# A change to a kernel

A Trainium2 kernel in raw Bass. Each change is traced through the code before it is run; then its result is given, and at the end why.

## The inputs

From the reference program:

~~~python
D_MODEL = 1024
BATCH = 1
SEQ = 1024
DEPTH = 1
N_META = 16
RWKV_HEADS = 8
HEAD_SIZE = 64
RWKV_WIDTH = RWKV_HEADS * HEAD_SIZE
CONV_GROUPS = 8
CONV_WIDTH = D_MODEL // 2
CONV_K = 3
DECAY_LORA = 64
AAA_LORA = 64
GATE_LORA = 128
N_EXPERTS = 32
TOP_K = 4
D_FF = D_MODEL
SWIGLU_ALPHA = 1.702
SWIGLU_LIMIT = 7.0
MOE_BLOCK = 128
NORM_EPS = 1e-5
LNX_EPS = 64e-5
IN_COLS = 3 * RWKV_WIDTH + 3 * CONV_WIDTH + 2 * D_MODEL
kernel_name = "hybrid_rwkv7_shortconv_moe_block"
_drawn_inputs = setup_inputs
def setup_inputs(seed: int = 0) -> dict:
    key = jax.random.key(seed)
    ks = iter(jax.random.split(key, 48))
    f32 = jnp.float32
    R, C, D = RWKV_WIDTH, CONV_WIDTH, D_MODEL
    def nrm(shape, scale):
        return scale * jax.random.normal(next(ks), shape, f32)
    def uni(shape):
        return jax.random.uniform(next(ks), shape, f32, 0.2, 0.8)
    n = jnp.arange(R, dtype=f32) / (R - 1)
    w0_base = (-6.5 + 5.0 * n ** 0.85)[None, :]
    return {
        "x": nrm((BATCH, SEQ, D), 1.0),
        "meta_tokens": nrm((N_META, D), 1.0),
        "ln1_g": 1.0 + nrm((DEPTH, D), 0.01),
        "w_in": nrm((DEPTH, D, IN_COLS), D ** -0.5),
        "mu_r": uni((DEPTH, R)),
        "mu_k": uni((DEPTH, R)),
        "mu_v": uni((DEPTH, R)),
        "mu_w": uni((DEPTH, D)),
        "mu_a": uni((DEPTH, D)),
        "mu_g": uni((DEPTH, D)),
        "w0": w0_base + nrm((DEPTH, R), 0.1),
        "w_w1": nrm((DEPTH, D, DECAY_LORA), D ** -0.5),
        "w_w2": nrm((DEPTH, DECAY_LORA, R), 0.1 * DECAY_LORA ** -0.5),
        "a0": nrm((DEPTH, R), 0.1),
        "w_a1": nrm((DEPTH, D, AAA_LORA), D ** -0.5),
        "w_a2": nrm((DEPTH, AAA_LORA, R), AAA_LORA ** -0.5),
        "w_g1": nrm((DEPTH, D, GATE_LORA), D ** -0.5),
        "w_g2": nrm((DEPTH, GATE_LORA, R), GATE_LORA ** -0.5),
        "k_k": 0.85 + nrm((DEPTH, R), 0.05),
        "k_a": 1.0 + nrm((DEPTH, R), 0.05),
        "r_k": nrm((DEPTH, R), 0.1),
        "lnx_g": 1.0 + nrm((DEPTH, R), 0.01),
        "lnx_b": nrm((DEPTH, R), 0.01),
        "w_o_rwkv": nrm((DEPTH, R, D), R ** -0.5),
        "conv_w": nrm((DEPTH, CONV_K, C), CONV_K ** -0.5),
        "w_o_conv": nrm((DEPTH, C, D), C ** -0.5),
        "w_o": nrm((DEPTH, D, D), D ** -0.5),
        "ln2_g": 1.0 + nrm((DEPTH, D), 0.01),
        "w_router": nrm((DEPTH, D, N_EXPERTS), D ** -0.5),
        "b_router": nrm((DEPTH, N_EXPERTS), 0.01),
        "w_e_gate": nrm((DEPTH, N_EXPERTS, D, D_FF), D ** -0.5),
        "b_e_gate": nrm((DEPTH, N_EXPERTS, D_FF), 0.01),
        "w_e_up": nrm((DEPTH, N_EXPERTS, D, D_FF), D ** -0.5),
        "b_e_up": nrm((DEPTH, N_EXPERTS, D_FF), 0.01),
        "w_e_down": nrm((DEPTH, N_EXPERTS, D_FF, D), D_FF ** -0.5),
        "b_e_down": nrm((DEPTH, N_EXPERTS, D), 0.01),
        "lnf_g": 1.0 + nrm((D,), 0.01),
    }
def setup_inputs(seed=0):
    import zlib
    import numpy as np
    out = dict(_drawn_inputs(seed))
    spreads = {}
    factors = {'mu_w': 8.0,
     'w_w1': 6.143,
     'w_w2': 4.264,
     'lnx_g': 13.944,
     'lnx_b': 13.353,
     'b_e_gate': 23.103,
     'b_e_up': 29.151,
     'b_e_down': 53.166,
     'lnf_g': 154.469,
     'ln2_g': 3.18,
     'b_router': 2.936}
    for name, (base, spread) in spreads.items():
        noise = np.random.default_rng([zlib.crc32(name.encode()), seed]).standard_normal(out[name].shape)
        drawn = base * np.exp(spread * noise) if base else spread * noise
        out[name] = jnp.asarray(drawn.astype(out[name].dtype))
    for name, factor in factors.items():
        out[name] = (out[name] * factor).astype(out[name].dtype)
    return out
~~~

## The kernel

This version passes the check below. Parts that the changes do not touch are left out, as marked.

~~~python
from contextlib import ExitStack
import concourse.bass as bass
from concourse import mybir
class Plan:
    def __init__(self, nc, at):
        self.nc, self.at = nc, at
    def __call__(self, name, shape, dt=mybir.dt.float32):
        size = 4
        for n in shape[1:]:
            size *= n
        t = self.nc.alloc_sbuf_tensor_at(name, shape, dt, offset=self.at)
        self.at += (size + 31) // 32 * 32
        return t[(slice(None),) * len(shape)]
def mixing_program(nc, ctx, a, bank, keep, shared):
    f32 = mybir.dt.float32
    f32r = mybir.dt.float32r
    u32 = mybir.dt.uint32
    ALU = mybir.AluOpType
    ACT = mybir.ActivationFunctionType
    AX = mybir.AxisListType
    D = 1024
    META = 16
    TOK = 1040
    NT = 10
    TP = TOK // NT
# ... lines 26 to 31 left out
    NU = 2 * NT
# ... lines 33 to 37 left out
    def sem(name):
        return ctx.enter_context(nc.semaphore(name))
# ... lines 40 to 52 left out
    X = wk("X", [TP, NU, 128])
# ... lines 54 to 56 left out
    S = wk("S", [128, NT + 1, HS])
# ... lines 58 to 82 left out
    vrows = s0("vrows", [84, 128])
# ... lines 84 to 104 left out
    ring = com("ring", [128, 3, KT, 128])
# ... lines 106 to 132 left out
    shared.update(mT=mT, wo_t=wo_t, after_wo=wk.at + 4 * KT * D)
    VEC = {}
    at = 0
    for name, n in (('mu_w', 8), ('mu_a', 8), ('mu_g', 8), ('ln1_g', 8), ('mu_r', 4), ('mu_k', 4), ('mu_v', 4), ('w0', 4),
                    ('a0', 4), ('k_k', 4), ('k_a', 4), ('r_k', 4), ('lnx_g', 4), ('lnx_b', 4), ('conv_w', 12)):
        VEC[name] = at
# ... lines 139 to 148 left out
    PE_J += [('xa', g) for g in range(3)] + [('X', 0, b) for b in range(NB)]
    STEPS = [(l, b) for l in range(1, LEVELS) for b in range(NB)]
    for i in range(len(STEPS) + 2):
        if i < len(STEPS):
            PE_J.append(('P',) + STEPS[i])
        if 1 <= i <= len(STEPS):
            PE_J.append(('D',) + STEPS[i - 1])
        if i >= 2 and STEPS[i - 2][0] < LEVELS - 1:
            PE_J.append(('X',) + STEPS[i - 2])
# ... lines 158 to 168 left out
    DVE_J = (['k_d', 'k', 'kkr'] + [('cs', c) for c in range(NT)]
             + ['csx', 'km', 'kmod', 'nmax', 'nrec', 'kk', 'at', 'ba', 'bh', 'kh', 'pc', 'r_d', 'r', 'rkb', 'rt', 'v_d', 'v']
# ... lines 171 to 180 left out
    class Order:
        def __init__(self, sem, labels):
            self.sem, self.labels, self.next = sem, {x: i for i, x in enumerate(labels)}, 0
            assert len(self.labels) == len(labels)
        def done(self, eng, label, j, passed=None):
            eng.wait_ge(self.sem, j * len(self.labels) + self.labels[label] + 1)
            if passed is not None:
                eng.sem_inc(passed, 1)
        def mark(self, ins, label):
            assert self.labels[label] == self.next, label
# ... lines 191 to 196 left out
    vec_in = sem("vec_in")
# ... lines 198 to 225 left out
    pool_passed = sem("pool_passed")
# ... lines 227 to 239 left out
        return w[:, bass.ds(c0, n)].rearrange("(k p) c -> p k c", p=128)
    def x_tile(t):
        if t == 0:
# ... lines 243 to 256 stand in the diff
        sp.dma_start(lraw[:, :, 0:64], cols(a['w_w1'], 0, 64)).then_inc(lora_in, 16)
        sp.dma_start(lraw[:, :, 64:128], cols(a['w_a1'], 0, 64)).then_inc(lora_in, 16)
        sp.dma_start(lraw[:, :, 128:256], cols(a['w_g1'], 0, 128)).then_inc(lora_in, 16)
# ... lines 260 to 266 left out
        with sp.Fori(0, NJ - 1) as j:
            sp.wait_ge(k_ps, j * NCH + NCH)
            sp.sem_inc(sp_passed, 1)
# ... lines 270 to 278 left out
        with sp.Fori(0, NJ - 1) as j:
            for i in range(3):
                sp.wait_ge(conv_ps, j * 12 + 4 * i + 4)
                sp.sem_inc(sp_passed, 1)
                load(i, (j + 1) * 128 + RW * (3 + i))
        def load_gate(d, into, arrived, i):
            if i < 2:
                sp.dma_start(into[:, i, :, :], cols(w_in, d * 128 + 6 * RW + D * i)).then_inc(arrived[i], 16)
# ... lines 287 to 297 left out
        with sp.Fori(0, KT // 2 - 1) as dd:
            for s, (into, arrived) in enumerate(((ring, ring_in), (ring2, ring2_in))):
                sp.wait_ge(gate_ps, dd * 8 + 4 * s + 4)
                sp.sem_inc(sp_passed, 1)
# ... lines 302 to 310 left out
    def on_gpsimd(pool):
# ... lines 312 to 316 left out
        def select(out, op, base, pattern, cm, fill):
            step(nc.gpsimd.affine_select(out=out, in_=out, compare_op=op, fill=fill, base=base, pattern=pattern,
                                         channel_multiplier=cm))
# ... lines 320 to 328 left out
        for m in range(4):
            select(mask4[:, m, :], ALU.is_gt if m % 2 == 0 else ALU.is_ge, 0, [[1, TP]], -1, 0.0)
# ... lines 331 to 334 left out
        select(m0t, ALU.is_gt, 0, [[0, 64], [1, 2]], 0, 0.0)
        for l in range(1, LEVELS - 1):
# ... lines 337 to 341 left out
            select(v, ALU.is_gt, b, [[b, 128 // b], [0, b]], -1, 0.0)
            select(v, ALU.is_gt, h, [[0, 128 // b], [-1, b]], 0, 0.0)
        pool.wait_ge(vec_done, 1)
        pool.wait_ge(w2_in, 48)
        with pool.Fori(0, NJ) as j:
            pool.wait_ge(col_free, j + 1)
            pool.sem_inc(pool_passed, 1)
            pool_j.mark(nc.gpsimd.tensor_copy(vj[:, 0:10], vec[:, VEC['mu_r']:VEC['mu_r'] + 40].rearrange(
# ... lines 350 to 352 left out
            for b in range(NB):
                dve_j.done(pool, ('A', 4 * b + 3), j, pool_passed)
                part = slice(4 * b, 4 * b + 4)
                pool_j.mark(nc.gpsimd.tensor_tensor(Tm[:, part, :], AT[:, part, 0, :], m0t[:, 0:TP].unsqueeze(1).to_broadcast([TP, 4, TP]),
# ... lines 357 to 497 left out
    def on_vector(dve):
# ... lines 499 to 529 left out
        for m in range(2):
# ... lines 531 to 533 left out
            nc.vector.tensor_tensor(o1[:, m, :], o1[:, m, :], o2[:, m, 0:TOK], ALU.add).then_inc(lora_mix, 1)
# ... lines 535 to 542 left out
        with dve.Fori(0, NJ) as j:
# ... lines 544 to 554 left out
            dve_j.mark(nc.vector.tensor_scalar(kk[:, :], k_t[:, :], pj('k_k'), None, ALU.mult), 'kkr')
# ... lines 556 to 562 left out
            dve_j.mark(nc.vector.tensor_scalar(pb[:, 1, 2:], a_t[:, :], 1.0, pj('k_a'), ALU.subtract, ALU.mult), 'km')
# ... lines 564 to 613 left out
            for g in range(2):
                pe_j.done(dve, ('m', g), j)
                tt(('m', g), mxt[:, 5 * g:5 * g + 5, :], bank[2 + g][:, 0:5 * HS].rearrange("p (c n) -> p c n", n=HS),
                   id2.unsqueeze(1).to_broadcast([128, 5, HS]), ALU.add)
            for g in range(2):
                pe_j.done(dve, ('nn', g), j)
                tt(('nn', g), np_[:, 5 * g:5 * g + 5, :], bank[4 + g][:, 0:5 * HS].rearrange("p (c n) -> p c n", n=HS),
                   pc[:, 5 * g:5 * g + 5].unsqueeze(2).to_broadcast([128, 5, HS]), ALU.mult)
            dve_j.mark(nc.vector.memset(S[:, 0, :], 0.0), 'S0')
            dve_j.done(dve, ('nn', 0), j)
            dve_j.mark(nc.vector.tensor_copy(S[:, 1, :], np_[:, 0, :]), ('S', 0))
            for c in range(1, NT):
# ... lines 626 to 628 left out
                stt(('S', c), S[:, c + 1, :], bank[6][:, HS * (c % 2):HS * (c % 2 + 1)], pc[:, c:c + 1], np_[:, c, :], ALU.mult, ALU.add)
            for g in range(2):
                pe_j.done(dve, ('u', g), j)
                for h in range(2):
                    tt(('u', g, h), U.rearrange("p (c h) n -> p c h n", h=2)[:, 5 * g:5 * g + 5, h, :],
                       bank[2 + 2 * g + h][0:TP, 0:5 * HS].rearrange("p (c n) -> p c n", n=HS),
                       X.rearrange("p (c h) n -> p c h n", h=2)[:, 5 * g:5 * g + 5, h, HS:128], ALU.add)
# ... lines 636 to 638 left out
            for c in range(NCH):
                pe_j.done(dve, ('mean', c), j)
                stt(('yc', c), y_t[:, CH * c:CH * (c + 1)], bank[2 + c][:, 0:CH], -1.0 / HS, y_t[:, CH * c:CH * (c + 1)],
                    ALU.mult, ALU.add)
# ... lines 643 to 648 left out
            dve_j.mark(nc.vector.tensor_scalar(y_t[:, :], y_t[:, :], pj('lnx_g'), pj('lnx_b'), ALU.mult, ALU.add), 'yaff')
            dve_j.done(dve, 'yaff', j)
            tt('ysum', y_t[:, :], y_t[:, :], kk[:, :], ALU.add)
# ... lines 652 to 678 left out
        with dve.Fori(0, NJ) as j:
# ... lines 680 to 684 left out
            for w in range(3):
                scal = vec[:, VEC['conv_w'] + 4 * w:VEC['conv_w'] + 4 * w + 4][:, bass.ds(j, 1)]
                if w == 0:
                    ins = nc.vector.tensor_scalar(c1[:, :], cpb[:, 1, 0:TOK], scal, None, ALU.mult)
                else:
                    ins = nc.vector.scalar_tensor_tensor(out=c1[:, :], in0=cpb[:, 1, w:w + TOK], scalar=scal, in1=c1[:, :],
                                                         op0=ALU.mult, op1=ALU.add)
# ... lines 692 to 697 left out
        def gate_steps(dd, last):
            for s in range(2):
                for c in range(NCH):
# ... lines 701 to 706 left out
                    nc.vector.tensor_tensor(mT[:, bass.ds(2 * dd + s, 1), CH * c:CH * (c + 1)].rearrange("p a t -> p (a t)"),
                                            gt[:, b, 0, :], gt[:, b, 1, :], ALU.add).then_inc(gate_mul, 1)
# ... lines 709 to 712 left out
                            weights_lo(c - 1, dd * 2 + 3 * NJ + 2 + c)
        with dve.Fori(0, KT // 2 - 1) as dd:
            gate_steps(dd, False)
# ... lines 716 to 722 stand in the diff
            if t >= 2:
                pe.wait_ge(xnT_done, 2 * (t - 1))
            for k in range(KT):
# ... lines 726 to 754 left out
        with pe.Fori(0, NJ) as j:
# ... lines 756 to 806 left out
            def transpose_r(i, l, b):
# ... lines 808 to 811 left out
                pe_j.mark(ins, ('X', l, b))
# ... lines 813 to 965 left out
def experts_program(nc, ctx, a, bank, shared, out):
    f32 = mybir.dt.float32
    f32r = mybir.dt.float32r
    u32 = mybir.dt.uint32
    ALU = mybir.AluOpType
    ACT = mybir.ActivationFunctionType
    AX = mybir.AxisListType
    D = 1024
    META = 16
    TOK = 1040
    NT = 10
    TP = TOK // NT
    KT = D // 128
    E = 32
    TOPK = 4
# ... lines 981 to 983 left out
    ROWS = 128
    OV = 32
    WIDE = ROWS + OV
    MAXR = shared['rounds']
    SLOTS = shared['slots']
    MAXQ = 96
    assert MAXR < MAXQ
# ... lines 991 to 998 left out
    hn_d, h_d, slot_d, bias_d = shared['hn_d'], shared['h_d'], shared['slot_d'], shared['bias_d']
    def sem(name):
        return ctx.enter_context(nc.semaphore(name))
# ... lines 1002 to 1005 left out
    table = sb("table", [1, MAXQ + 1], u32)
    starts = sb("starts", [1, MAXQ + 1], u32)
    kind_row = sb("kind_row", [128, 3, ROWS], f32r)
    kind_ov = sb("kind_ov", [128, 3, OV])
# ... lines 1010 to 1015 stand in the diff
    g2_b = rt("g2_b", [TP, D])
    assert rt.at <= shared['after_wo'] - 4 * KT * D
    rt = Plan(nc, shared['after_wo'])
    bias_rows = rt("bias_rows", [E, 3, D])
    bias_hi = rt("bias_hi", [E, 3, D], f32r)
    bias_lo = rt("bias_lo", [E, 3, D], f32r)
    kind_f = rt("kind_f", [128, 3, ROWS])
# ... lines 1023 to 1027 left out
    top_i = rt("top_i", [TP, NT, 8], u32)
# ... lines 1029 to 1036 left out
    before = rt("before", [TP, NT + 1, E])
# ... lines 1038 to 1044 left out
    dest = rt("dest", [TP, NT * TOPK], u32)
    tok_gate = rt("tok_gate", [TP, NT * TOPK, 2], u32)
    no_slot = rt("no_slot", [99, ROWS, 2], u32)
# ... lines 1048 to 1053 stand in the diff
    single_end = rt("single_end", [TP, E])
    ended = rt("ended", [TP, 2, E])
    q_wide = rt("q_wide", [TP, 1])
# ... lines 1057 to 1064 left out
    assert rt.at <= 229344, rt.at
    raw_first = Plan(nc, raw_at)("raw_first", [128, 4, HK, HC])
    assert 4 * HK * HC <= KT * TOK
    ex = Plan(nc, sb.at)
    raw_rest = ex("raw_rest", [128, NRAW - 4, HK, HC])
    def raw_piece(j):
        s = j % NRAW
        return raw_first[:, s, :, :] if s < 4 else raw_rest[:, s - 4, :, :]
# ... lines 1073 to 1079 stand in the diff
    g_t = ex("g_t", [ROWS, HC])
    s_t = ex("s_t", [ROWS, HC])
    u_t = ex("u_t", [ROWS, HC])
    g_ov = ex("g_ov", [128, 128])
    s_ov = ex("s_ov", [128, 128])
    u_ov = ex("u_ov", [128, 128])
    a_hi = ex("a_hi", [128, KT, ROWS], f32r)
    a_lo = ex("a_lo", [128, KT, ROWS], f32r)
# ... lines 1088 to 1096 stand in the diff
    row_ov = ex("row_ov", [128, 2], u32)
    fin_junk = ex("fin_junk", [TP, D])
    gf_b = ex("gf_b", [TP, D])
    assert ex.at <= 229344, ex.at
# ... lines 1101 to 1104 left out
    pool_const = sem("pool_const")
# ... lines 1106 to 1130 left out
    bias_lo_done = sem("bias_lo_done")
    bias_out = sem("bias_out")
    kind_done = sem("kind_done")
# ... lines 1134 to 1147 left out
    alo_done = sem("alo_done")
    aov_done = sem("aov_done")
    y_read = sems("y_read", 2)
# ... lines 1151 to 1156 stand in the diff
    xT_ps = sems("xT_ps", 4)
    xhi_done = sems("xhi_done", 2)
    xlo_done = sems("xlo_done", 2)
    xov_done = sems("xov_done", 2)
    sp_passed = sem("sp_passed_e")
    pool_passed = sem("pool_passed_e")
    y_out = sems("y_out", 2)
    gf_in = sem("gf_in")
    fsq_done = sem("fsq_done")
    fstd_done = sem("fstd_done")
    frs_done = sem("frs_done")
# ... lines 1168 to 1174 stand in the diff
        if j < 8:
            return (w_gate, w_up)[j // 2 % 2], j % 2, j // 4
        return w_down, (j - 8) // 2, j % 2
    def on_sync(sp):
# ... lines 1179 to 1181 left out
        for t in range(NT):
            sp.wait_ge(hn_done, t + 1)
            sp.dma_start(hn_d[TP * t:TP * (t + 1), :], hn[:, t % 2, :]).then_inc(hn_out[t % 2], 16)
            sp.dma_start(h_d[TP * t:TP * (t + 1), :], h_all[:, t, :]).then_inc(h_out, 16)
            if t == 5:
                sp.wait_ge(bias_hi_done, 1)
                sp.dma_start(bias_rows_d[:, :, 0, :], bias_hi.bitcast(f32)).then_inc(bias_out, 16)
                sp.wait_ge(bias_lo_done, 1)
                sp.dma_start(bias_rows_d[:, :, 1, :], bias_lo.bitcast(f32)).then_inc(bias_out, 16)
        sp.wait_ge(table_done, 1)
        n_wide = sp.value_load(starts[0:1, MAXQ:MAXQ + 1], min_val=1, max_val=E)
# ... lines 1193 to 1195 left out
        sp.wait_ge(bias_out, 32)
        def load(e_reg, n, j, wide):
# ... lines 1198 to 1201 left out
            sp.sem_inc(sp_passed, 1)
# ... lines 1203 to 1211 left out
        for first, last, wide in ((0, n_wide, True), (n_wide, rounds, False)):
# ... lines 1213 to 1218 left out
        sp.wait_ge(y_out[0], rounds * 16 + 16)
        sp.sem_inc(sp_passed, 1)
        sp.wait_ge(y_out[1], n_wide * 32 + 32)
        sp.sem_inc(sp_passed, 1)
        for t in range(NT):
            sp.dma_start(h_all[:, t, :], h_d[TP * t:TP * (t + 1), :]).then_inc(tile_got[t], 16)
# ... lines 1225 to 1231 left out
        for s in range(NRAW):
            sp.wait_ge(raw_in[s], rounds * (16 * NPIECE // NRAW) + 16)
            sp.sem_inc(sp_passed, 1)
    def on_gpsimd(pool):
# ... lines 1236 to 1239 left out
        nc.gpsimd.memset(tri, 1.0).then_inc(pool_const, 1)
        pool.wait_ge(pool_const, 1)
        nc.gpsimd.affine_select(out=tri, in_=tri, compare_op=ALU.is_gt, fill=0.0, base=0,
                                pattern=[[1, TP]], channel_multiplier=-1).then_inc(pool_const, 1)
        nc.gpsimd.iota(iota_e, pattern=[[1, E]], base=0, channel_multiplier=0,
                       allow_small_or_imprecise_dtypes=True).then_inc(pool_const, 1)
        nc.gpsimd.iota(first_slot, pattern=[[SLOTS, E]], base=0, channel_multiplier=0,
# ... lines 1247 to 1268 stand in the diff
            for k in range(TOPK):
                a = t * TOPK + k
                nc.gpsimd.indirect_dma_start(out=slot_d, out_offset=bass.IndirectOffsetOnAxis(ap=dest[:, a:a + 1], axis=0),
                                             in_=tok_gate[:, a, :], in_offset=None).then_inc(scattered, 16)
        pool.wait_ge(table_done, 1)
        n_wide = pool.value_load(starts[0:1, MAXQ:MAXQ + 1], min_val=1, max_val=E)
        rounds = pool.value_load(table[0:1, MAXQ:MAXQ + 1], min_val=2, max_val=MAXR - 1)
# ... lines 1276 to 1293 stand in the diff
            if wide:
                for c in range(4):
                    pool.dma_start(next_ov[OV * c:OV * (c + 1), :], slot_d[bass.ds(start + ROWS, OV), :]).then_inc(idx_in[1], 16)
            pool.wait_ge(idx_in[0], r * 16 + 16)
            pool.sem_inc(pool_passed, 1)
            nc.gpsimd.indirect_dma_start(out=x_rows, out_offset=None, in_=hn_d,
                                         in_offset=bass.IndirectOffsetOnAxis(ap=next_t[:, 0:1], axis=0)).then_inc(rows_in[0], 16)
            if wide:
                pool.wait_ge(idx_in[1], r * 64 + 64)
                pool.sem_inc(pool_passed, 1)
                nc.gpsimd.indirect_dma_start(out=xo_rows[0:OV, :], out_offset=None, in_=hn_d,
                                             in_offset=bass.IndirectOffsetOnAxis(ap=next_ov[0:OV, 0:1], axis=0)
                                             ).then_inc(rows_in[1], 16)
        def get_biases(r):
            e = pool.value_load(table[0:1, bass.ds(r, 1)], min_val=0, max_val=E - 1)
# ... lines 1309 to 1314 stand in the diff
            with pool.Fori(first, last) as r:
# ... lines 1316 to 1328 stand in the diff
                    pool.wait_ge(slot_kept, r * 2 + 2)
                    pool.wait_ge(ov_rows, r * 2 + 2)
# ... lines 1331 to 1338 stand in the diff
                    pool.wait_ge(piece_used, r * NPIECE + 10 + NRING)
                pool.sem_inc(pool_passed, 1)
                get_biases(r + 1)
                pool.wait_ge(y_read[0], r * 2 + 4)
                pool.sem_inc(pool_passed, 1)
                nc.gpsimd.indirect_dma_start(out=h_d, out_offset=bass.IndirectOffsetOnAxis(ap=slot_t[:, 0:1], axis=0),
                                             in_=y_rows, in_offset=None, compute_op=ALU.add).then_inc(y_out[0], 16)
                if wide:
                    pool.wait_ge(y_read[1], r * 2 + 4)
                    pool.sem_inc(pool_passed, 1)
                    for n in range(2):
                        nc.gpsimd.indirect_dma_start(out=h_parts, out_offset=bass.IndirectOffsetOnAxis(ap=row_ov[:, n:n + 1], axis=0),
                                                     in_=yo_rows[:, n, :], in_offset=None, compute_op=ALU.add).then_inc(y_out[1], 16)
        pool.wait_ge(bias_got, rounds * 16 + 16)
        pool.wait_ge(rows_in[0], rounds * 16 + 16)
        pool.sem_inc(pool_passed, 1)
    def on_scalar(act):
        def gate_exp(u):
            act.wait_ge(gexp_in, u + 1)
            nc.scalar.activation(gates[:, u, :], gates[:, u, :], ACT.Exp).then_inc(gexp_done, 1)
        for t in range(NT + 1):
# ... lines 1360 to 1366 stand in the diff
                u = t - 1
                act.wait_ge(hnT_ps, u + 1)
# ... lines 1369 to 1374 left out
            if t < NT:
# ... lines 1376 to 1380 left out
                nc.scalar.activation(rstd[:, t:t + 1], ss[:, t:t + 1], ACT.Sqrt, bias=eps_t[0:TP, :], scale=1.0 / D
# ... lines 1382 to 1386 left out
        n_wide = act.value_load(starts[0:1, MAXQ:MAXQ + 1], min_val=1, max_val=E)
# ... lines 1388 to 1392 left out
        def x_hi_part(r, f, wide):
            act.wait_ge(xT_ps[f], r + 1)
# ... lines 1395 to 1397 left out
            else:
                nc.scalar.activation(x_ov[:, 4 * (f - 2):4 * (f - 2) + 4, :], tx[:, :, 0:OV], ACT.Copy).then_inc(xov_done[f - 2], 1)
# ... lines 1400 to 1411 left out
        for first, last, wide in ((0, n_wide, True), (n_wide, rounds, False)):
            with act.Fori(first, last) as r:
                for j in range(NPIECE):
# ... lines 1415 to 1420 left out
                    if j in (10, 11):
                        n = j - 10
                        if j == 10:
                            act.wait_ge(y_out[0], r * 16 + 16)
                            if wide:
                                act.wait_ge(y_out[1], r * 32 + 32)
                                act.wait_ge(slot_kept, r * 2 + 2)
                            else:
                                act.wait_ge(slot_kept, r + n_wide + 1)
                        act.wait_ge(piece_used, r * NPIECE + j + 1 + NRING)
                        nc.scalar.activation(y_rows[:, HC * n:HC * (n + 1)], y_ps[n][:, :], ACT.Copy,
                                             scale=slot_t[:, 1:2].bitcast(f32)).then_inc(y_read[0], 1)
                        if wide and j == 11:
                            act.wait_ge(ov_used, r * NPIECE + NPIECE)
                            for n in range(2):
                                nc.scalar.activation(yo_rows[:, n, :], ov_ps[n][:, 0:128], ACT.Copy,
                                                     scale=slot_ov[:, 1:2].bitcast(f32)).then_inc(y_read[1], 1)
# ... lines 1438 to 1461 left out
        for t in range(NT):
# ... lines 1463 to 1467 left out
            nc.scalar.activation(frs[:, t:t + 1], fss[:, t:t + 1], ACT.Sqrt, bias=eps_t[0:TP, :], scale=1.0 / D
                                 ).then_inc(fstd_done, 1)
    def on_vector(dve):
        steps = [0]
        def link(ins):
            steps[0] += 1
            ins.then_inc(route, 1)
            dve.wait_ge(route, steps[0])
# ... lines 1476 to 1480 left out
        def choose(u):
            dve.wait_ge(logit_ps, u + 1)
            nc.vector.tensor_tensor(lg[:, u % 2, :], bank[6 + u % 2][0:TP, 0:E], br_b, ALU.add).then_inc(lg_read, 1)
            dve.wait_ge(lg_read, u + 1)
            link(nc.vector.max(top_v[:, u, :], lg[:, u % 2, :]))
            link(nc.vector.max_index(top_i[:, u, :], top_v[:, u, :], lg[:, u % 2, :]))
# ... lines 1487 to 1493 stand in the diff
            nc.vector.tensor_tensor(before[:, u + 1, :], before[:, u, :], chosen[:, u, :], ALU.add).then_inc(chosen_done, 1)
            dve.wait_ge(chosen_done, u + 1)
        def place(u):
            dve.wait_ge(rank_ps, u + 1)
            nc.vector.tensor_tensor(rank[:, u % 2, :], bank[6 + u % 2][0:TP, E:2 * E], first_slot, ALU.add).then_inc(rank_read, 1)
            dve.wait_ge(rank_read, u + 1)
            link(nc.vector.tensor_tensor(slot_at[:, u % 2, :, :], onehot[:, u % 2, :, :],
                                         rank[:, u % 2, :].unsqueeze(1).to_broadcast([TP, TOPK, E]), ALU.mult))
            link(nc.vector.tensor_reduce(dest_f[:, u, :], slot_at[:, u % 2, :, :], axis=AX.X, op=ALU.add))
            nc.vector.tensor_copy(dest[:, TOPK * u:TOPK * (u + 1)], dest_f[:, u, :]).then_inc(dest_done, 1)
# ... lines 1504 to 1510 stand in the diff
        for t in range(NT):
            if t % 2 == 0:
                dve.wait_ge(h_in[t // 2], 48 if t == 0 else 32)
            for n in range(2):
                dve.wait_ge(wo_ps, 2 * t + n + 1)
                nc.vector.tensor_tensor(h_all[:, t, 512 * n:512 * (n + 1)], bank[2 * (t % 2) + n][0:TP, :],
                                        h_all[:, t, 512 * n:512 * (n + 1)], ALU.add).then_inc(wo_add, 1)
# ... lines 1518 to 1529 left out
            if t >= 2:
                place(t - 2)
# ... lines 1532 to 1547 stand in the diff
        link(nc.vector.memset(over, 1.0))
        link(nc.vector.tensor_tensor_scan(wide_end, over, wides, 0.0, ALU.mult, ALU.add))
        link(nc.vector.tensor_tensor_scan(single_end, over, singles, 0.0, ALU.mult, ALU.add))
        link(nc.vector.tensor_scalar(n_wide_f, wide_end[:, E - 1:E], 1.0, None, ALU.max))
        link(nc.vector.tensor_scalar(single_end, single_end, n_wide_f, None, ALU.add))
        link(nc.vector.tensor_scalar(total_f, n_wide_f, 1.0, None, ALU.add))
        link(nc.vector.tensor_tensor(total_f, total_f, single_end[:, E - 1:E], ALU.max))
        link(nc.vector.tensor_scalar(ended[:, 0, :], wide_end, iota_q, None, ALU.is_le))
        link(nc.vector.tensor_reduce(q_wide, ended[:, 0, :], axis=AX.X, op=ALU.add))
        link(nc.vector.tensor_scalar(ended[:, 1, :], single_end, iota_q, None, ALU.is_le))
        link(nc.vector.tensor_reduce(q_single, ended[:, 1, :], axis=AX.X, op=ALU.add))
        link(nc.vector.tensor_tensor(ended[:, 1, :], ended[:, 1, :], single_end, ALU.mult))
        link(nc.vector.tensor_reduce(q_first, ended[:, 1, :], axis=AX.X, op=ALU.max))
# ... lines 1561 to 1564 left out
        link(nc.vector.tensor_tensor(q_e, q_e, q_wide, ALU.add))
        link(nc.vector.tensor_tensor(q_start, iota_q, q_first, ALU.subtract))
        link(nc.vector.scalar_tensor_tensor(out=q_start, in0=q_start, scalar=float(ROWS), in1=q_kind, op0=ALU.mult, op1=ALU.mult))
        link(nc.vector.scalar_tensor_tensor(out=q_start, in0=q_e, scalar=float(SLOTS), in1=q_start, op0=ALU.mult, op1=ALU.add))
        link(nc.vector.tensor_scalar(q_out[:, 1:2], q_start, float(E * SLOTS), None, ALU.min))
        nc.vector.tensor_scalar(q_out[:, 0:1], q_e, float(E - 1), None, ALU.min).then_inc(q_done, 1)
# ... lines 1571 to 1576 left out
        n_wide = dve.value_load(starts[0:1, MAXQ:MAXQ + 1], min_val=1, max_val=E)
# ... lines 1578 to 1596 left out
        for first, last, wide in ((0, n_wide, True), (n_wide, rounds, False)):
# ... lines 1598 to 1600 left out
            with dve.Fori(first, last) as r:
                for j in range(NPIECE):
# ... lines 1603 to 1609 left out
                    if j in (3, 7):
# ... lines 1611 to 1616 left out
                        for t, (gp, up, g, s, u) in enumerate(tiles):
                            dve.wait_ge(gu_read[t], r * 4 + 2 * h + 4)
                            nc.vector.scalar_tensor_tensor(out=u, in0=u, scalar=1.0, in1=g, op0=ALU.add, op1=ALU.mult
# ... lines 1620 to 1646 left out
    def on_tensor(pe):
# ... lines 1648 to 1657 left out
        def rank_tile(u):
            pe.wait_ge(chosen_done, u + 1)
            if u == 0:
                pe.wait_ge(pool_const, 2)
# ... lines 1662 to 1700 left out
        n_wide = pe.value_load(starts[0:1, MAXQ:MAXQ + 1], min_val=1, max_val=E)
        rounds = pe.value_load(table[0:1, MAXQ:MAXQ + 1], min_val=2, max_val=MAXR - 1)
        pe.wait_ge(kind_done, 1)
        def x_part(r, f, wide):
# ... lines 1705 to 1712 left out
            ins.then_inc(xT_ps[f], 1)
# ... lines 1714 to 1745 left out
        for first, last, wide in ((0, n_wide, True), (n_wide, rounds, False)):
            with pe.Fori(first, last) as r:
# ... lines 1748 to 1780 left out
                for j in range(8, NPIECE):
# ... lines 1782 to 1791 left out
                    if j < 10:
                        pe.wait_ge(y_read[0], r * 2 + 1 + n)
                        nc.tensor.matmul(y_ps[n][:, :], kind_row[:, 2, :], bias_t[:, HC * n:HC * (n + 1)],
# ... lines 1795 to 1808 left out
            if wide:
                pe.wait_ge(aov_done, n_wide * 2 + 1)
                pe.wait_ge(y_read[1], n_wide * 2 + 2)
                for f in range(2):
                    pe.wait_ge(xov_done[f], n_wide + 1)
                pe.sem_inc(pe_passed, 1)
    return on_sync, on_gpsimd, on_scalar, on_vector, on_tensor
def program(nc, a, out):
    f32 = mybir.dt.float32
    u32 = mybir.dt.uint32
    TOK, D, E, TOPK, ROWS = 1040, 1024, 32, 4, 128
    TP, NT = 104, 10
    MAXR = (TOK * TOPK + E * (ROWS - 1)) // ROWS + 2
    with ExitStack() as ctx:
        bank = [ctx.enter_context(nc.psum_tensor(f"bank{i}", [128, 512], f32)) for i in range(8)]
        hn_d = nc.dram_tensor("hn_d", (TOK + ROWS, D), f32).ap()
        h_d = nc.dram_tensor("h_d", (TOK + ROWS, D), f32).ap()
        slots = (TOK + ROWS - 1) // ROWS * ROWS
        slot_d = nc.dram_tensor("slot_d", ((E + 1) * slots, 2), u32).ap()
        bias_d = nc.dram_tensor("bias_d", (E, 6, D), f32).ap()
        keep = Plan(nc, (nc.sbuf_base + 63) // 64 * 64)
        shared = dict(ident=keep("ident", [128, 128]), eps_t=keep("eps_t", [128, 1]))
        shared['start'] = keep.at + 256
        at_h = Plan(nc, shared['start'])
        shared['h_all'] = at_h("h_all", [TP, NT, D])
        shared['after_h'] = at_h.at
        shared['zero_out'] = ctx.enter_context(nc.semaphore("zero_out"))
        for name in ("wo_add", "gate_mul"):
            shared[name] = ctx.enter_context(nc.semaphore(name))
        shared["h_in"] = [ctx.enter_context(nc.semaphore(f"h_in{n}")) for n in range(NT // 2)]
        shared["wo_in"] = [ctx.enter_context(nc.semaphore(f"wo_in{n}")) for n in range(2)]
        empty_rows = [hn_d[TOK:TOK + ROWS, :]]
        shared.update(hn_d=hn_d, h_d=h_d, slot_d=slot_d, slots=slots, bias_d=bias_d, rounds=MAXR, empty_rows=empty_rows,
                      zeroed=16 * len(empty_rows))
        mixing = mixing_program(nc, ctx, a, bank, keep, shared)
        assert keep.at <= shared['start']
# ... lines 1845 to 1864 left out
            for part in (mixing, experts):
                part[4](pe)
# ... lines 1867 to 1872 stand in the diff
    from concourse import mybir as _mybir
# ... lines 1874 to 1881 stand in the diff
        ap = nc.dram_tensor(f"in_{name}", x.shape, _mybir.dt.from_np(x.dtype), kind="ExternalInput").ap()
        a[name] = ap if name in ('meta_tokens', 'lnf_g') else ap[0]
# ... lines 1884 to 1886 left out
    return r.results[0]["out_0"].reshape(1, 1024, 1024)
~~~

## The check

Each version is built for the chip and then run in the instruction-level simulator with its race detector on. The run must end, and the outputs must be finite and agree with the reference within bounds. A version can fail by a data race, a semaphore race, a deadlock, NaN or inf, wrong values, a read of memory that it has not written, or a refusal by the build. The simulator fills memory that was never written with NaN and refuses most reads of bytes that still belong to an earlier tile.

## Change 1, to the kernel above

~~~diff
--- before.py
+++ after.py
@@ -243,14 +243,10 @@
             return [((0, META), a['meta_tokens']), ((META, TP), a['x'][0:TP - META, :])]
         return [((0, TP), a['x'][TP * t - META:TP * (t + 1) - META, :])]
     def on_sync(sp):
+        sp.dma_start(vrows[:, :], a['vectors']).then_inc(vec_in, 16)
         for t in range(NT):
             for (p0, p1), src in x_tile(t):
                 sp.dma_start(x_in[p0:p1, t, :], src).then_inc(x_got[t], 16)
-        for name in ('mu_w', 'mu_a', 'mu_g', 'ln1_g', 'mu_r', 'mu_k', 'mu_v', 'w0', 'a0', 'k_k', 'k_a', 'r_k', 'lnx_g', 'lnx_b'):
-            n = a[name].shape[0] // 128
-            sp.dma_start(vrows[VEC[name]:VEC[name] + n, :], a[name].rearrange("(k p) -> k p", p=128)).then_inc(vec_in, 16)
-        sp.dma_start(vrows[VEC['conv_w']:VEC['conv_w'] + 12, :], a['conv_w'].rearrange("w (k p) -> (w k) p", p=128)
-                     ).then_inc(vec_in, 16)
         sp.wait_ge(dve_c, 6)
         for rows in shared['empty_rows']:
             sp.dma_start(rows, zero[0:rows.shape[0], 0:rows.shape[1]]).then_inc(zero_out, 16)
@@ -716,7 +712,7 @@
         gate_steps(KT // 2 - 1, True)
     def on_tensor(pe):
         pe.wait_ge(pool_c, 2)
-        pe.wait_ge(vec_in, 16 * 15)
+        pe.wait_ge(vec_in, 16)
         nc.tensor.transpose(bank[7][:, 0:84], vrows[:, :], ident[0:84, 0:84]).then_inc(vec_ps, 1)
         for t in range(NT):
             pe.wait_ge(xn_done, t + 1)
@@ -1010,6 +1006,7 @@
     fss = sb("fss", [TP, NT])
     frs = sb("frs", [TP, NT])
     dump = sb("dump_e", [128, 16])
+    LAST_COUNTS = (TOK - 1) // ROWS
     rt = Plan(nc, sb.at)
     hn = rt("hn", [TP, 2, D])
     junk = rt("junk_e", [TP, D])
@@ -1048,6 +1045,8 @@
     cnt = rt("cnt", [TP, E])
     over = rt("over", [TP, E])
     full = rt("full", [TP, E])
+    marks = rt("marks", [TP, E, LAST_COUNTS + 1])
+    passed = rt("passed", [TP, E, LAST_COUNTS + 1])
     wides = rt("wides", [TP, E])
     wide_end = rt("wide_end", [TP, E])
     singles = rt("singles", [TP, E])
@@ -1073,7 +1072,6 @@
     w_hi = ex("w_hi", [128, NRING, HK, HC], f32r)
     w_lo = ex("w_lo", [128, NRING, HK, HC], f32r)
     x_rows = ex("x_rows", [ROWS, D])
-    xo_rows = ex("xo_rows", [ROWS, D])
     x_hi = ex("x_hi", [128, KT, ROWS], f32r)
     x_lo = ex("x_lo", [128, KT, ROWS], f32r)
     x_ov = ex("x_ov", [128, KT, OV])
@@ -1088,9 +1086,13 @@
     a_ov = ex("a_ov", [128, KT, OV])
     y_rows = ex("y_rows", [ROWS, D])
     yo_rows = ex("yo_rows", [128, 2, 128])
+    xo_rows = ex("xo_rows", [ROWS, D])
+    assert ex.at - 4 * D >= rt.at
     bias_t = ex("bias_t", [128, D], f32r)
     next_t = ex("next_t", [ROWS, 2], u32)
     next_ov = ex("next_ov", [128, 2], u32)
+    mid_t = ex("mid_t", [ROWS, 2], u32)
+    mid_ov = ex("mid_ov", [128, 2], u32)
     slot_t = ex("slot_t", [ROWS, 2], u32)
     slot_ov = ex("slot_ov", [128, 2], u32)
     part_ov = ex("part_ov", [128, 2], u32)
@@ -1151,6 +1153,7 @@
     pe_passed = sem("pe_passed_e")
     idx_in = sems("idx_in", 2)
     slot_kept = sem("slot_kept")
+    mid_kept = sem("mid_kept")
     ov_rows = sem("ov_rows")
     rows_in = sems("rows_in", 2)
     pads_done = sem("pads_done")
@@ -1168,7 +1171,6 @@
     fin_done = sem("fin_done")
     out_done = sem("out_done")
     X_WIDE = (7, 8, 9, 10)
-    LAST_COUNTS = (TOK - 1) // ROWS
     def x_bank(f, wide):
         return ov_ps[0] if f == 1 and not wide else tx_ps
     def piece_of(j):
@@ -1247,22 +1249,34 @@
                        allow_small_or_imprecise_dtypes=True).then_inc(pool_const, 1)
         nc.gpsimd.iota(iota_q, pattern=[[0, 1]], base=0, channel_multiplier=1,
                        allow_small_or_imprecise_dtypes=True).then_inc(pool_const, 1)
+        nc.gpsimd.iota(marks, pattern=[[0, E], [ROWS, LAST_COUNTS + 1]], base=0, channel_multiplier=0,
+                       allow_small_or_imprecise_dtypes=True).then_inc(pool_const, 1)
         nc.gpsimd.memset(kind_f, 1.0).then_inc(pool_const, 1)
-        pool.wait_ge(pool_const, 6)
+        pool.wait_ge(pool_const, 7)
         nc.gpsimd.affine_select(out=kind_f, in_=kind_f, compare_op=ALU.is_ge, fill=0.0, base=0,
                                 pattern=[[-2, 3], [0, ROWS]], channel_multiplier=1).then_inc(pool_const, 1)
-        pool.wait_ge(pool_const, 7)
+        pool.wait_ge(pool_const, 8)
         nc.gpsimd.affine_select(out=kind_f, in_=kind_f, compare_op=ALU.is_ge, fill=0.0, base=1,
                                 pattern=[[2, 3], [0, ROWS]], channel_multiplier=-1).then_inc(pool_const, 1)
         nc.gpsimd.iota(no_slot, pattern=[[1, ROWS], [0, 2]], base=TOK, channel_multiplier=0).then_inc(pool_const, 1)
-        pool.wait_ge(pool_const, 9)
+        pool.wait_ge(pool_const, 10)
         nc.gpsimd.memset(no_slot[:, :, 1], 0).then_inc(pool_const, 1)
         nc.gpsimd.iota(tok_gate, pattern=[[TP, NT], [0, TOPK], [0, 2]], base=0, channel_multiplier=1).then_inc(pool_const, 1)
-        pool.wait_ge(pool_const, 10)
+        pool.wait_ge(pool_const, 11)
         rows = slot_d.rearrange("(n q s) a -> n q (s a)", q=99, s=ROWS)
         for n in range((E + 1) * SLOTS // ROWS // 99):
             pool.dma_start(rows[n], no_slot.rearrange("q s a -> q (s a)")).then_inc(no_slot_out, 16)
         pool.wait_ge(no_slot_out, 16 * ((E + 1) * SLOTS // ROWS // 99))
+        nc.gpsimd.memset(xo_rows, 0.0).then_inc(pads_done, 1)
+        nc.gpsimd.memset(bias_t.bitcast(f32), 0.0).then_inc(pads_done, 1)
+        nc.gpsimd.iota(part_ov, pattern=[[4, 2]], base=0, channel_multiplier=0).then_inc(pads_done, 1)
+        pool.wait_ge(pads_done, 3)
+        for c in range(1, 4):
+            nc.gpsimd.iota(part_ov[OV * c:OV * (c + 1), :], pattern=[[4, 2]], base=c, channel_multiplier=0).then_inc(pads_done, 1)
+        pool.wait_ge(pads_done, 6)
+        pool.dma_start(h_d[TOK:TOK + 64, :], xo_rows[OV:OV + 64, :]).then_inc(y_out[0], 16)
+        for n in range(2):
+            pool.dma_start(h_d[TOK + 64 + OV * n:TOK + 64 + OV * (n + 1), :], xo_rows[96:128, :]).then_inc(y_out[1], 16)
         for t in range(NT):
             pool.wait_ge(dest_done, t + 1)
             pool.wait_ge(gate_done, t + 1)
@@ -1276,18 +1290,6 @@
         pool.wait_ge(scattered, 16 * NT * TOPK)
         pool.wait_ge(hn_out[0], 16 * (NT // 2))
         pool.wait_ge(hn_out[1], 16 * (NT // 2))
-        pool.wait_ge(bias_out, 32)
-        pool.wait_ge(kind_done, 2)
-        nc.gpsimd.memset(xo_rows, 0.0).then_inc(pads_done, 1)
-        nc.gpsimd.memset(bias_t.bitcast(f32), 0.0).then_inc(pads_done, 1)
-        nc.gpsimd.iota(part_ov, pattern=[[4, 2]], base=0, channel_multiplier=0).then_inc(pads_done, 1)
-        pool.wait_ge(pads_done, 3)
-        for c in range(1, 4):
-            nc.gpsimd.iota(part_ov[OV * c:OV * (c + 1), :], pattern=[[4, 2]], base=c, channel_multiplier=0).then_inc(pads_done, 1)
-        pool.wait_ge(pads_done, 6)
-        pool.dma_start(h_d[TOK:TOK + 64, :], xo_rows[OV:OV + 64, :]).then_inc(y_out[0], 16)
-        for n in range(2):
-            pool.dma_start(h_d[TOK + 64 + OV * n:TOK + 64 + OV * (n + 1), :], xo_rows[96:128, :]).then_inc(y_out[1], 16)
         def gather(r, wide):
             start = pool.value_load(starts[0:1, bass.ds(r, 1)], min_val=0, max_val=E * SLOTS)
             pool.dma_start(next_t, slot_d[bass.ds(start, ROWS), :]).then_inc(idx_in[0], 16)
@@ -1309,6 +1311,7 @@
             pool.dma_start(bias_t[0:6, :], bias_d[bass.ds(e, 1), :, :].rearrange("a n c -> (a n) c")).then_inc(bias_got, 16)
         h_parts = h_d.rearrange("t (m x) -> (t m) x", x=128)
         gather(0, True)
+        pool.wait_ge(bias_out, 32)
         get_biases(0)
         pool.wait_ge(h_out, 16 * NT)
         for first, last, wide in ((0, n_wide, True), (n_wide, rounds, False)):
@@ -1316,13 +1319,22 @@
                 pool.wait_ge(rows_in[0], r * 16 + 16)
                 if wide:
                     pool.wait_ge(rows_in[1], r * 16 + 16)
+                nc.gpsimd.tensor_copy(mid_t, next_t).then_inc(mid_kept, 1)
+                if wide:
+                    nc.gpsimd.tensor_copy(mid_ov, next_ov).then_inc(mid_kept, 1)
+                    pool.wait_ge(mid_kept, r * 2 + 2)
+                else:
+                    pool.wait_ge(mid_kept, r + n_wide + 1)
+                pool.sem_inc(pool_passed, 1)
+                pool.wait_ge(xT_ps[3 if wide else 1], r + 1)
+                gather(r + 1, wide)
                 pool.wait_ge(y_out[0], r * 16 + 16)
                 pool.wait_ge(y_out[1], r * 32 + 32 if wide else n_wide * 32 + 32)
                 pool.sem_inc(pool_passed, 1)
-                nc.gpsimd.tensor_copy(slot_t, next_t).then_inc(slot_kept, 1)
+                nc.gpsimd.tensor_copy(slot_t, mid_t).then_inc(slot_kept, 1)
                 if wide:
-                    nc.gpsimd.tensor_copy(slot_ov, next_ov).then_inc(slot_kept, 1)
-                    nc.gpsimd.tensor_scalar(row_ov, next_ov[:, 0:1].to_broadcast([128, 2]), 8.0, None, ALU.mult).then_inc(ov_rows, 1)
+                    nc.gpsimd.tensor_copy(slot_ov, mid_ov).then_inc(slot_kept, 1)
+                    nc.gpsimd.tensor_scalar(row_ov, mid_ov[:, 0:1].to_broadcast([128, 2]), 8.0, None, ALU.mult).then_inc(ov_rows, 1)
                     pool.wait_ge(ov_rows, r * 2 + 1)
                     pool.sem_inc(pool_passed, 1)
                     nc.gpsimd.tensor_tensor(row_ov, row_ov, part_ov, ALU.add).then_inc(ov_rows, 1)
@@ -1331,8 +1343,6 @@
                 else:
                     pool.wait_ge(slot_kept, r + n_wide + 1)
                 pool.sem_inc(pool_passed, 1)
-                pool.wait_ge(xT_ps[3 if wide else 1], r + 1)
-                gather(r + 1, wide)
                 if wide:
                     pool.wait_ge(ov_used, r * NPIECE + 10)
                 else:
@@ -1360,7 +1370,7 @@
             if t == 3:
                 act.wait_ge(bias_in, 48)
                 nc.scalar.activation(bias_hi, bias_rows, ACT.Copy).then_inc(bias_hi_done, 1)
-                act.wait_ge(pool_const, 8)
+                act.wait_ge(pool_const, 9)
                 nc.scalar.activation(kind_row, kind_f, ACT.Copy).then_inc(kind_done, 1)
                 nc.scalar.activation(kind_ov, kind_f[:, :, 0:OV], ACT.Copy).then_inc(kind_done, 1)
             if t >= 1:
@@ -1487,7 +1497,7 @@
             nc.vector.tensor_tensor(gates[:, u, :], top_v[:, u, 0:TOPK], top_v[:, u, 0:1].to_broadcast([TP, TOPK]),
                                     ALU.subtract).then_inc(gexp_in, 1)
             link(nc.vector.tensor_copy(top_f[:, u, :], top_i[:, u, 0:TOPK]))
-            dve.wait_ge(pool_const, 5)
+            dve.wait_ge(pool_const, 6)
             link(nc.vector.tensor_tensor(onehot[:, u % 2, :, :], iota_e.unsqueeze(1).to_broadcast([TP, TOPK, E]),
                                          top_f[:, u, :].unsqueeze(2).to_broadcast([TP, TOPK, E]), ALU.is_equal))
             link(nc.vector.tensor_reduce(chosen[:, u, :], onehot[:, u % 2, :, :].rearrange("p k e -> p e k"), axis=AX.X, op=ALU.add))
@@ -1504,7 +1514,7 @@
             dve.wait_ge(gexp_done, u + 1)
             link(nc.vector.tensor_reduce(gsum[:, u:u + 1], gates[:, u, :], axis=AX.X, op=ALU.add))
             link(nc.vector.reciprocal(gsum[:, u:u + 1], gsum[:, u:u + 1]))
-            dve.wait_ge(pool_const, 11)
+            dve.wait_ge(pool_const, 12)
             nc.vector.tensor_scalar(tok_gate[:, TOPK * u:TOPK * (u + 1), 1].bitcast(f32), gates[:, u, :], gsum[:, u:u + 1], None,
                                     ALU.mult).then_inc(gate_done, 1)
         link(nc.vector.memset(before[:, 0, :], 0.0))
@@ -1532,16 +1542,13 @@
             if t == 4:
                 dve.wait_ge(bias_hi_done, 1)
                 nc.vector.tensor_tensor(bias_lo, bias_rows, bias_hi.bitcast(f32), ALU.subtract).then_inc(bias_lo_done, 1)
+        place(NT - 2)
         choose(NT - 1)
-        place(NT - 2)
         place(NT - 1)
         dve.wait_ge(rank_ps, NT + 1)
         link(nc.vector.tensor_copy(cnt, bank[0][0:TP, 0:E]))
-        link(nc.vector.tensor_scalar(full, cnt, 0.5, None, ALU.is_gt))
-        link(nc.vector.scalar_tensor_tensor(out=full, in0=cnt, scalar=float(ROWS), in1=full, op0=ALU.is_gt, op1=ALU.add))
-        for m in range(2, LAST_COUNTS + 1):
-            link(nc.vector.scalar_tensor_tensor(out=full, in0=cnt, scalar=float(m * ROWS), in1=full,
-                                                op0=ALU.is_gt, op1=ALU.add))
+        link(nc.vector.tensor_tensor(passed, cnt.unsqueeze(2).to_broadcast([TP, E, LAST_COUNTS + 1]), marks, ALU.is_gt))
+        link(nc.vector.tensor_reduce(full, passed, axis=AX.X, op=ALU.add))
         link(nc.vector.tensor_scalar(over, cnt, float(ROWS), None, ALU.is_gt))
         link(nc.vector.scalar_tensor_tensor(out=wides, in0=cnt, scalar=float(WIDE) + 0.5, in1=over, op0=ALU.is_lt, op1=ALU.mult))
         link(nc.vector.scalar_tensor_tensor(out=singles, in0=wides, scalar=-2.0, in1=full, op0=ALU.mult, op1=ALU.add))
@@ -1867,6 +1874,7 @@
 _INS = ['x', 'meta_tokens', 'ln1_g', 'w_in', 'mu_r', 'mu_k', 'mu_v', 'mu_w', 'mu_a', 'mu_g', 'w0', 'w_w1', 'w_w2', 'a0', 'w_a1', 'w_a2',
         'w_g1', 'w_g2', 'k_k', 'k_a', 'r_k', 'lnx_g', 'lnx_b', 'w_o_rwkv', 'conv_w', 'w_o_conv', 'w_o', 'ln2_g', 'w_router', 'b_router',
         'w_e_gate', 'b_e_gate', 'w_e_up', 'b_e_up', 'w_e_down', 'b_e_down', 'lnf_g']
+_VECTORS = ['mu_w', 'mu_a', 'mu_g', 'ln1_g', 'mu_r', 'mu_k', 'mu_v', 'w0', 'a0', 'k_k', 'k_a', 'r_k', 'lnx_g', 'lnx_b', 'conv_w']
 def kernel(**inputs):
     import numpy as _np
     import concourse.bacc as _bacc
@@ -1874,8 +1882,10 @@
     from concourse.bass_utils import run_bass_kernel_spmd as _run
     nc = _bacc.Bacc("TRN2", target_bir_lowering=False, num_devices=1)
     arrays, a = {}, {}
-    for name in _INS:
-        x = _np.ascontiguousarray(inputs[name])
+    laid_out = {name: inputs[name] for name in _INS if name not in _VECTORS}
+    laid_out['vectors'] = _np.concatenate([_np.asarray(inputs[name]).reshape(-1, 128) for name in _VECTORS])[None]
+    for name, x in laid_out.items():
+        x = _np.ascontiguousarray(x)
         if name in ('w_e_gate', 'w_e_up', 'w_e_down'):
             x = _np.ascontiguousarray(x.reshape(1, 32, 2, 4, 128, 2, 512).transpose(0, 1, 2, 5, 4, 3, 6)).reshape(1, 32, 2, 2, 128, 2048)
         arrays[f"in_{name}"] = x
~~~

### Trace

1. The diff, in order.
- on_sync: one DMA of `a['vectors']` into `vrows`, `vec_in` +16, replaces fifteen.
- on_tensor: `vec_in` wait 240 becomes 16.
- `LAST_COUNTS` is defined earlier; `marks` and `passed` [104, 32, 9] join plan `rt`.
- `xo_rows` moves behind `yo_rows` in plan `ex`, with an assert; `mid_t`, `mid_ov` and semaphore `mid_kept` are new.
- Pool: a `marks` iota, shifting `pool_const` thresholds; the pads block moves before the scatters; waits on `bias_out` and `kind_done` leave their old place.
- Pool loop: copy into `mid_t`, `gather(r + 1)` before the `y_out` waits, `slot_t` from `mid_t`.
- act and dve: `pool_const` thresholds 8→9, 5→6, 11→12.
- dve: `place(NT - 2)` before `choose(NT - 1)`; `full` by one compare and a reduce.
- host: `vectors` is concatenated.

2. `vectors`. Do its rows match `VEC`? `_VECTORS` follows the VEC order: 4 × 8 + 10 × 4 + 12 = 84 rows, the height of `vrows`. `conv_w` (1, 3, 512) reshaped to (12, 128) gives row w*4+k, which is `(w k) p`. The added `[None]` is undone by `ap[0]`. One DMA gives 16, and PE waits for 16. The printed uses of the fifteen names as separate `a[...]` entries are all in the removed lines. This closes.

3. `pool_const`, counted: tri memset 1, select 2, iota_e 3, first_slot 4, iota_q 5, marks 6, kind_f memset 7; wait 7; select 8; wait 8; select 9; no_slot iota 10; wait 10; memset 11; tok_gate 12; wait 11. Act's 9 covers the second kind_f select, dve's 6 covers marks, and dve's 12 covers tok_gate. PE's 2 is unmoved. Each threshold gained exactly one after the inserted increment.

4. `full`. cnt > 0, 128, ..., 1024 is nine marks, with LAST_COUNTS = 1039 // 128 = 8. The old form added cnt > 0.5, > 128, then m = 2..8, nine terms too. Counts are whole, so 0 and 0.5 agree. Both inputs are SBUF fp32 starting at partition 0; `passed` is written by the linked compare before the reduce. `marks` is written by Pool and read after dve's wait for 6 in `choose`. Legal and equal.

5. `place(8)` before `choose(9)`. It waits `rank_ps` 9, whose rank_tile(8) waits `chosen_done` 9, posted by choose(8). It reads `bank[6]`, `onehot[:, 0]`; choose(9) uses `bank[7]` and `onehot[:, 1]`. Its gate part needs gate_exp(8), hence gexp_in 9, again from choose(8). No printed line makes it need choose(9). PE's exact order around these is left out. No cycle appears.

6. Space. `rt` grows 2 × 9 × 32 × 4 = 2304 bytes, `ex` by 64. The totals have left-out terms, so they cannot be formed; the growth is small and both plans assert 229344. `assert ex.at - 4 * D >= rt.at` sits right after `xo_rows`, so it compares that tile's start with the end of `rt`.

7. Early pads. Can the memsets hit live routing tiles? `xo_rows`, `bias_t` and `part_ov` all lie at or above `rt.at` by that assert, so no `rt` tile overlaps. `pads_done` reaches 3 then 6 before the DMAs, as three instructions and three iotas. The pad DMAs read partitions 32 to 127 of `xo_rows`; gather(0) writes only `xo_rows[0:OV]`. They write `h_d` rows 1040 to 1167, while sync writes 0 to 1039. `y_out` starts 16 and 32 as before. Whether a mixing tile that once lay at those addresses is finished with depends on Pool's entry waits at 1236-1239, which are left out.

8. Loop counts. r = 0 wide: `mid_kept` 2, wait 2. r = n_wide - 1: 2*n_wide, wait equal. r = n_wide single: 2*n_wide + 1, wait n_wide + n_wide + 1. Last r: n_wide + rounds. All exact. `next_t` is copied after `idx_in` (inside gather) and `rows_in`; the wait on `mid_kept` comes before gather overwrites it. `mid_t` is overwritten next round after `slot_kept`, and `mid_ov` after `ov_rows`. GpSimd copies therefore have semaphore waits between dependent ones, as the Trainium skill (GPSIMD Engine Reference) asks between Q7 cores' work.

9. Does gathering before the `y_out` wait deadlock? Pool in round r waits `xT_ps` r + 1. For r = 0, the tensor part before or in the loop supplies it after rows_in 16. For later r, the next round's transposes stand in the tensor part's round r - 1; they need rows gathered in Pool's iteration r - 1, which have been issued. Act's `slot_kept` wait at piece 10 of r - 1 was already met in that iteration. Only round r's own `slot_kept` is delayed, and it is needed at act's piece 10 of round r. The `y_out` scatter of r - 1 was issued before iteration r. No cycle. The `x_rows` overwrite follows its last transpose through `xT_ps[3]` or `[1]`.

10. The removed waits. `kind_done`: kind_f is read by Act at t = 3, ahead on the same strict FIFO of the exps that lead to `gate_done` 10, which Pool awaits. `bias_out`: it now stands after `gather(0, True)` and before `get_biases(0)`, so the `bias_d` read stays ordered. Is its other duty, freeing `bias_hi` and `bias_lo`, still served? Gather(0) writes `x_rows`, then Act writes `x_hi` and `x_ov` and dve writes `x_lo`; `ex` overlays `rt`.

11. Measuring that back from E = end of `ex`: two final 4096 tiles, 256 bytes of small tiles, bias_t 4096 and xo_rows 4096 put `xo_rows` at E - 16640; x_rows is 35328 lower, at E - 51968, and x_ov ends at E - 38656. `bias_hi` and `bias_lo` cover rt start + 12288 to + 36864, followed by 1536 for kind_f and the rest R. With S = R plus the slack under `xo_rows`, they span E - 42752 - S to E - 18176 - S, which overlaps if S is under 33792. R and the slack hold left-out terms, so overlap is possible but not established.

12. What still orders those two sync DMAs? They are issued at t = 5, before the hn DMAs of t = 6 to 9, whose completions Pool awaits by `hn_out` 80 on each. The Trainium skill (DMA: Bandwidth & Descriptors) says semaphore writes are strongly ordered after every earlier write from that SDMA engine, and when a later descriptor completes, earlier ones have finished reading. The bias DMAs' SBUF side is a read, which is what matters here; yet engine sets may differ: `bias_hi` has 32 partitions, hn 104, so k for hn is 13 against up to 16 for the bias. Three engines could be uncovered. This is a thin point, decided by unseen addresses and not closable. The weight tiles remain behind sync's own `bias_out` wait.

13. Weighing. Nothing certain was found. The open risk is a race of the first gather with the bias stores (B), if the tiles overlap. The riskiest new access otherwise is the early `gather(r + 1)` into `next_t`, closed by the `mid_kept` wait. The forecast is a pass, with B as the main alternative.

Verdict before the run: it passes the check (chance of passing: 66 in 100).

### Result

The version failed with a data race.

~~~text
RaceCondition: Single-core race (core 0)
WRITE(x_rows_188) without proper synchronization with prior op READ(bias_lo_138) that updates bias_out to 32, but this WRITE only waited on bias_out >= 0. Both are SDMA packets (numbered per (queue, engine) ring, over the whole run, in the order their producers registered them): prior is packets on HWDGE queue of SP (qSPDynamicHW) engines 0,1,2,3,4,5,6,7,8,9,10,11,12,13,14,15 (#104 on engine 0); current is packets on SWDGE queue 0 (qPoolDynamic) engines 0,1,2,3,4,5,6,7,8,9,10,11,12,13,14,15 (#54 on engine 0): different DMA queues, and nothing but a waited semaphore orders packets across queues [cut]
Prior Instruction I-432 :  SP DMACopy wait:S[bias_lo_done]>=1 out=[dt.float32@bias_d_set+1024:[[2048, 96], [1, 1], [1, 1024]]] in=[dt.float32@bias_lo_138_set:[[3072, 32], [1024, 3], [1, 1024]]] queue=qSPDynamicHW mode=Copy oob_is_err=True cce_op=AluOpType.bypass single_packet=False ant_dge_precooked=False  update:S[bias_out]+=16
Current Instruction I-1199 :  PL DMACopy out=[dt.float32@x_rows_188_set:[[1024, 128], [1, 1024]]] in=[dt.float32@hn_d_set:[[1024, 1168], [1, 1024]], dt.uint32@next_t_205_set:[[2, 128], [1, 1]], R[Pool_last_index_1197]] queue=qPoolDynamic mode=Copy oob_is_err=True cce_op=AluOpType.bypass single_packet=False ant_dge_precooked=False  update:S[rows_in0]+=16
~~~

## Trying a fix

Steps 10 to 12 found this fault: the prior op, I-432, reads `bias_lo` and brings `bias_out` to 32; the current op, I-1199, is `gather(0, True)` writing overlaid `x_rows` after waiting only for 0. The moved wait must precede that gather, covering both stores.

~~~diff
--- before.py
+++ after.py
@@ -1311,6 +1311,6 @@
             pool.dma_start(bias_t[0:6, :], bias_d[bass.ds(e, 1), :, :].rearrange("a n c -> (a n) c")).then_inc(bias_got, 16)
         h_parts = h_d.rearrange("t (m x) -> (t m) x", x=128)
+        pool.wait_ge(bias_out, 32)
         gather(0, True)
-        pool.wait_ge(bias_out, 32)
         get_biases(0)
         pool.wait_ge(h_out, 16 * NT)
~~~

Both bias stores must land before Pool issues the first gather, so neither source can be overwritten early, and `get_biases(0)` stays covered. SP issues the stores at t = 5 without needing that gather, so no cycle appears, and no count or space total changes. The loop's early gather was not reached by the first report. It leaves the main risk of a hidden second race. Chance of passing: 80 in 100.

The patched version passed the check.

The pass confirms that the moved wait cures the race, and that no second fault which this check can see lay behind it; the patched version was not run on a chip. The early pads, the early `gather(r + 1)` and the removed `kind_done` wait stand. Given up is the overlap of the first gather, its index loads included, with the bias stores. The forecast's remark on former mixing tiles guesses at left-out lines. Its opening says too much: steps 10 to 12 raised this fault as possible and left it open.

## Why change 1 failed

The deciding rule is the message's: packets on different queues are ordered by nothing but a waited semaphore. Before change 1, `pool.wait_ge(bias_out, 32)` stood ahead of the pads block and so of every gather. The Trainium skill (DMA: Bandwidth & Descriptors) supports harm on a chip, since only a full completion count shows that a DMA is done. Wrong bias rows would need a bias store to lag behind the gather; that was not run.

The trace in hindsight. Step 12 stopped short of its own finding, and the forecast of step 13 went wrong. Step 12 found that the `hn_out` waits could leave three engines uncovered, yet called it "a thin point, decided by unseen addresses and not closable", and step 13 forecast a pass with no line ordering the pair.

Step 11's sums recount correctly, and its condition S under 33792 is right for the two bias tiles taken together against `x_rows` to `x_ov`; for `bias_lo` against `x_rows` alone, S must lie between 17408 and 33792. Its finding, possible but not established, is fair too. The forecast of step 13 then took the overlap as more likely absent than present, without a line to show it.

The printed code leaned the other way. The removed `bias_out` wait stood ahead of Pool's first printed writes into plan `ex`, while the only printed Pool reader of `bias_d` comes later, in `get_biases`. The new assert also starts at `xo_rows`, so it does not claim that lower `ex` tiles are clear.

Steps 7 and 10 hold.

To carry over. When a change moves a DMA completion wait past the first write into an overlaid plan, list every buffer the wait protected, the DMA's SBUF source included. On an SP or ACT queue, completions of later DMAs that use fewer engines do not replace it.
